# A change to a kernel

A Trainium2 kernel in raw Bass. Each change is traced through the code before it is run; then its result is given, and at the end why.

## The inputs

From the reference program:

~~~python
D_MODEL = 1024
BATCH = 1
SEQ = 256
DEPTH = 2
N_A = DEPTH // 2
N_B = DEPTH - N_A
N_DENSE = (DEPTH + 1) // 2
N_MOE = DEPTH // 2
GLA_HEADS = 4
GLA_DK = D_MODEL // 2 // GLA_HEADS
GLA_DV = D_MODEL // GLA_HEADS
GLA_QK = GLA_HEADS * GLA_DK
GLA_V = GLA_HEADS * GLA_DV
GLA_GATE_RANK = 16
GLA_GATE_NORM = 16.0
GLA_CHUNK = 64
GLA_IN = 2 * GLA_QK + GLA_V + GLA_GATE_RANK + GLA_V
SB_HEADS = 8
SB_HEAD_DIM = D_MODEL // SB_HEADS
SB_BLOCK = 128
FFN_DIM = 2816
N_EXPERTS = 8
TOP_K = 2
EXPERT_DIM = 3584
RMS_EPS = 1e-6
HEAD_DIM = 64
A_HEADS = 16
A_WIDTH = A_HEADS * HEAD_DIM
DILATED_PAIRS = ((128, 1), (512, 4), (2048, 16))
B_HEADS = D_MODEL // (2 * HEAD_DIM)
B_QK_WIDTH = 2 * B_HEADS * HEAD_DIM
B_V_DIM = 2 * HEAD_DIM
B_WIDTH = B_HEADS * B_V_DIM
IN_WIDTHS = (A_WIDTH, A_WIDTH, A_WIDTH, A_WIDTH,
             B_QK_WIDTH, B_QK_WIDTH, B_WIDTH, B_WIDTH,
             D_MODEL, D_MODEL)
IN_TOTAL = sum(IN_WIDTHS)
ROPE_THETA = 500000.0
ROPE_DIM = HEAD_DIM // 4
def setup_inputs(seed=0):
    out = dict(first_inputs(seed))
    for name, value in second_inputs(seed + 1).items():
        if name != "x":
            out[name + "_2"] = value
    return out
def setup_inputs(seed=0):
    import zlib
    import numpy as np
    out = dict(_drawn_inputs(seed))
    spreads = {}
    factors = {'norm_w_2': 3.996, 'lambda_k1_2': 3.127, 'subln_w_2': 8.0}
    for name, (base, spread) in spreads.items():
        noise = np.random.default_rng([zlib.crc32(name.encode()), seed]).standard_normal(out[name].shape)
        drawn = base * np.exp(spread * noise) if base else spread * noise
        out[name] = jnp.asarray(drawn.astype(out[name].dtype))
    for name, factor in factors.items():
        out[name] = (out[name] * factor).astype(out[name].dtype)
    return out
~~~

## The kernel

This version passes the check below. Parts that the changes do not touch are left out, as marked.

~~~python
import math
from contextlib import ExitStack, nullcontext
import concourse.bass as bass
from concourse import mybir
F32 = mybir.dt.float32
F32R = mybir.dt.float32r
I32 = mybir.dt.int32
ALU = mybir.AluOpType
ACT = mybir.ActivationFunctionType
AX = mybir.AxisListType.X
P = 128
D = 1024
S = 256
TT = S // P
KC = D // P
EPS = 1e-6
SUB_EPS = 1e-5
GLA_H, GLA_DK, GLA_DV, GLA_C, GLA_RANK = 4, 128, 256, 64, 16
# ... lines 19 to 24 left out
N_PAIRS = N_EXPERTS // 2
FC = 256
FFN_STEPS = FFN_DIM // FC
# ... lines 28 to 36 stand in the diff
A_H, A_HD = 16, 64
B_H, B_HD = 8, 64
NEG = -1e30
# ... lines 40 to 51 left out
G_HEAD = G_BGATE + GLA_H
# ... lines 53 to 62 left out
def room(ctx, nc, name, shape, dt=F32):
    tensor = ctx.enter_context(nc.sbuf_tensor(name, shape, dt))
    rest = -(-(-math.prod(shape[1:]) // 8) * 32) % LINE
    if rest:
        ctx.enter_context(nc.sbuf_tensor(name + "_rest", [P, rest // 4], F32))
    return tensor
class Sem:
    def __init__(self, nc, ctx, name):
        self.sem = ctx.enter_context(nc.semaphore(name))
        self.base = 0
# ... lines 73 to 76 left out
class Sems:
    def __init__(self, K, names):
        self.of = {}
        for n in names:
            shared = names[n] if isinstance(names, dict) else n
            if shared not in K.sems:
                K.sems[shared] = Sem(K.nc, K.ctx, shared)
            self.of[n] = K.sems[shared]
# ... lines 85 to 91 left out
class Stream:
    def __init__(self, nc, ctx, prefix, high, low):
        self.nc, self.ctx, self.prefix, self.high, self.low = nc, ctx, prefix, high, low
        self.rounded = ctx.enter_context(nc.semaphore(prefix + "rounded"))
        self.split = ctx.enter_context(nc.semaphore(prefix + "split"))
        self.rounded_first = ctx.enter_context(nc.semaphore(prefix + "rounded_first"))
        self.split_first = ctx.enter_context(nc.semaphore(prefix + "split_first"))
        self.used = ctx.enter_context(nc.semaphore(prefix + "used"))
        self.landing = {}
        self.landed = {}
        self.last = {}
        self.tiles = []
        self.parts = {}
        self.issued = 0
        self.cursor = {"act": 0, "dve": 0}
        self.taken = 0
        self.slot = 0
        self.first_half = None
        self.unsplit = 0
    def splits(self, number):
        return number - self.unsplit
    def sem(self, slot):
        if slot not in self.landing:
            self.landing[slot] = self.ctx.enter_context(self.nc.semaphore(f"{self.prefix}landed_{slot}"))
# ... lines 116 to 124 left out
        self.last[name] = n
# ... lines 126 to 128 left out
    def ahead(self):
# ... lines 130 to 147 left out
    def round_tile(self, act, place, memory, landed, value, before, first_half=None):
# ... lines 149 to 183 left out
def build(nc, I, out, stop=None, cap=CAP):
    with ExitStack() as ctx:
        K = Core()
        K.nc, K.I, K.ctx, K.cap = nc, I, ctx, cap
        K.block = ctx.enter_context(nc.Block())
        def sb(name, shape, dt=F32):
            return room(ctx, nc, name, shape, dt)
        K.h = sb("h", [P, TT, D])
        K.xT = (sb("xT_high", [P, KC, S], F32R), sb("xT_low", [P, KC, S], F32R))
        K.xn = sb("xn", [P, TT, D])
        K.ring = sb("ring", [P, RING, SLOT])
        high, low = sb("w_high", [P, SPLIT, SLOT], F32R), sb("w_low", [P, SPLIT, SLOT], F32R)
        K.consts = sb("consts_sb", [P, N_CONST])
        K.stat, K.sums, K.sums2 = sb("stat", [P, 4, TT]), sb("sums", [P, 2, TT]), sb("sums_again", [P, 2, TT])
        K.rstd, K.rstd1 = sb("rstd", [P, TT]), sb("rstd_first", [P, TT])
        K.bank = [ctx.enter_context(nc.psum_tensor(f"bank{i}", [P, 512], F32)) for i in range(8)]
        K.W = Stream(nc, ctx, "w_", high, low)
        K.s_x00, K.s_x01, K.s_half, K.s_x1, K.s_ident, K.s_consts, K.s_out = (ctx.enter_context(nc.semaphore(n)) for n in ("x_loaded_00", "x_loaded_01", "first_half_landed", "x_loaded_1", "ident_loaded", "consts_loaded", "out_stored"))
        K.mm, K.evac_act, K.evac_dve = (Sem(nc, ctx, n) for n in ("matmul", "evac_act", "evac_dve"))
        K.norm = {n: Sem(nc, ctx, n) for n in ("sumsq", "var", "std", "rstd", "xT_psum", "xT_high", "xT_low", "rowed", "sumsq2", "chain_norm", "std2",
                                               "h_scaled", "scaled_first", "scaled")}
        K.norm["chain"] = K.norm["chain_norm"]
        K.wr = tuple(sb("route_w_" + n, [P, KC, N_EXPERTS], F32R) for n in ("high", "low"))
        K.s_wr_high, K.s_wr_low = (ctx.enter_context(nc.semaphore("route_w_" + n)) for n in ("rounded", "rest"))
        K.gains_twice = sb("gains_twice", [P, KC])
        K.s_twice = ctx.enter_context(nc.semaphore("gains_twice"))
        K.w_router = sb("w_router", [P, KC, N_EXPERTS])
        K.s_router = ctx.enter_context(nc.semaphore("moe_router_loaded"))
        K.s_rows = ctx.enter_context(nc.semaphore("rows_loaded"))
        K.s_rowed = ctx.enter_context(nc.semaphore("rows_times_norm"))
        K.row_of_norm, K.row_last = sb("row_of_norm", [P, D]), sb("row_last", [P, D])
        K.lam_in = sb("lam_in", [P, 2, 4, B_HD])
        K.sems = {}
# ... lines 217 to 221 left out
        K.hy = K.sems
        K.const = lambda name: K.consts[:, C_AT[name][0]:C_AT[name][0] + C_AT[name][1]]
        K.ident = K.const("ident")
        K.gains = K.const("gains")
        K.slots = [(i, K.ring[:, i, :]) for i in range(RING)]
        before_hybrid = ctx.enter_context(ExitStack())
        wide = room(before_hybrid, nc, "ring_wide", [P, RING_WIDE - RING, SLOT], F32)
        K.slots_wide = K.slots + [(RING + i, wide[:, i, :]) for i in range(RING_WIDE - RING)]
        K.put = nc.dram_tensor("expert_rows", (TT * S, D), F32).ap()
        K.s_put = ctx.enter_context(nc.semaphore("rows_put"))
# ... lines 232 to 313 left out
def plan_proj(K, name, n, slots, head=False, given=0):
    at = list(range(K.W.taken, K.W.taken + given))
# ... lines 316 to 324 left out
    I, wide = K.I, K.slots_wide
    K.t_gla = plan_proj(K, "gla_in_tiles", 6, wide, True)
    K.t_gla_out = plan_proj(K, "gla_out_tiles", 2, wide, True)
    K.t_ffn = {u: K.W.plan(wide, tile_parts(I["ffn_tiles"][i])) for i, u in enumerate(step_order(FFN_STEPS))}
    K.t_sb = [K.W.plan(wide, tile_parts(I["sb_in_tiles"][2 * SB_BLOCKS[j][0] + half])) for j, half in tile_order(6, True)]
    K.t_sb_out = plan_proj(K, "sb_out_tiles", 2, wide, True)
    K.t_moe = len(K.W.tiles)
# ... lines 332 to 337 left out
class Turn:
    def __init__(self, K, targets, banks, ready, second=None):
        self.K, self.targets, self.banks, self.ready, self.nt = K, targets, banks, ready, len(targets)
        self.second = second
        self.base = {}
        for name, n in (("sumsq", 4), ("var", 1), ("std", 1), ("rstd", 1), ("xT_psum", 4), ("xT_high", 8 * self.nt), ("xT_low", 8 * self.nt)):
            sem = K.norm[name]
            self.base[name] = sem.base
            sem.close(n)
# ... lines 347 to 359 left out
        K = self.K
# ... lines 361 to 369 left out
    def act(self, act, n, ts=range(TT)):
        K = self.K
        for j, (_, dst) in enumerate(self.targets):
            for t in ts:
# ... lines 374 to 377 left out
                for c in range(4):
                    ins = K.nc.scalar.activation(self.piece(dst[0], n, t, c), self.bank(n, t, c)[:, c * P:(c + 1) * P], ACT.Copy,
                                                 scale=self.gain(j, n, c))
# ... lines 381 to 383 left out
        K = self.K
# ... lines 385 to 396 left out
        K = self.K
# ... lines 398 to 409 left out
        self.K.nc.vector.scalar_tensor_tensor(out=self.K.stat[:, 0, :], in0=self.K.sums[:, 0, :], scalar=EPS * D, in1=self.K.sums[:, 1, :],
                                              op0=ALU.add, op1=ALU.add).then_inc(self.K.norm["var"].sem, 1)
# ... lines 412 to 417 left out
class LastNorm(Turn):
    def __init__(self, K, ready, row):
        self.row = row
        Turn.__init__(self, K, [], (), ready)
        for name, n in (("rowed", 3), ("scaled_first", 2), ("scaled", 2)):
            sem = K.norm[name]
            self.base[name] = sem.base
    def times_row(self, dve, n, ts=range(TT)):
        K = self.K
# ... lines 427 to 434 left out
        K = self.K
# ... lines 436 to 440 left out
        K = self.K
        self.wait(dve, "rowed", 2)
        K.nc.vector.tensor_scalar(K.h[:, 1, 0:512], K.h[:, 1, 0:512], K.rstd[:, 1:2], None, ALU.mult).then_inc(K.norm["scaled"].sem, 1)
        K.nc.vector.scalar_tensor_tensor(out=K.h[:, 1, 512:D], in0=K.h[:, 1, 512:D], scalar=K.rstd[:, 1:2], in1=self.row[:, 512:D],
                                         op0=ALU.mult, op1=ALU.mult).then_inc(K.norm["scaled"].sem, 1)
class TurnTwice(Turn):
    def __init__(self, K, targets, banks, ready, row, second):
        Turn.__init__(self, K, targets, banks, ready, second)
        self.row, self.two = row, {}
        for name, n in (("rowed", 4), ("sumsq2", 4), ("chain", 6), ("std2", 1), ("h_scaled", 4)):
            sem = K.norm[name]
            self.base[name] = sem.base
            sem.close(n)
    def times_row(self, dve, n):
        K = self.K
# ... lines 456 to 461 left out
        K = self.K
# ... lines 463 to 467 left out
        K, n = self.K, 0
# ... lines 469 to 484 left out
        K = self.K
# ... lines 486 to 502 left out
        K = self.K
# ... lines 504 to 508 left out
    first = [(0, 0), (1, 0), (0, 1), (1, 1)] if head else [(0, 0), (0, 1), (1, 0), (1, 1)]
    return first + [(j, half) for j in range(2, n) for half in range(2)]
def project(K, blocks, lhs, dst=None, head=None, tail=None, lhs_ready=(), target=lambda j: 0, between=None, begun=0):
    nc, W = K.nc, K.W
    n, first = len(blocks), W.taken
# ... lines 514 to 516 left out
    add = dst is None
# ... lines 518 to 602 left out
def block_half(nc, bank, lhs, W, place, t, half, pe, number, turned=None, closed=False):
# ... lines 604 to 609 left out
        last = matmul3(nc, bank[:], tuple(x[:, kk, t * P:(t + 1) * P] for x in lhs), W.operand(place, slice(k * 512, (k + 1) * 512)),
                       start=(kk == 0), stop=(kk == KC - 1 or closed and k == 3), skip_group_check=closed)
    return last
def transposes(nc, K, bank, srcs, width=P):
    for j, src in enumerate(srcs):
        last = nc.tensor.transpose(bank[:, j * width:(j + 1) * width], src, K.ident)
    return last
def gla(K, head):
    nc, W, B = K.nc, K.W, K.bank
    first, first_out = K.t_gla[0], K.t_gla_out[0]
# ... lines 620 to 622 left out
    with ExitStack() as ctx:
        def sb(name, shape):
            return room(ctx, nc, name, shape, F32)
        def sem(name):
            return K.ctx.enter_context(nc.semaphore(name))
# ... lines 628 to 1044 left out
def ffn(K, head):
    nc, W, B = K.nc, K.W, K.bank
    N, first = FFN_STEPS, W.taken
    W.taken += 3 * N
    number = K.t_ffn
# ... lines 1050 to 1204 left out
        def sb(name, shape):
            return room(ctx, nc, name, shape, F32)
# ... lines 1207 to 1553 left out
class ExpertSems:
    def __init__(self, nc, ctx, prefix, stream, first, value, scattered_before, put=0, splits=None, free=None, hh_at=None, unsplit=None, memory=None):
        (self.sel, self.gath, self.xh, self.xg, self.silu, self.hid, self.tp, self.hh, self.hT, self.ya, self.yv, self.gps,
         self.gst, self.sc, self.add, self.half) = (
            ctx.enter_context(nc.semaphore(prefix + n)) for n in
            ("chosen", "gathered", "x_rounded", "x", "silu", "hidden", "hiddenT_psum", "hiddenT_rounded", "hiddenT", "y_act",
             "y_dve", "gateT_psum", "gateT", "scattered", "added", "y_half"))
        self.stream, self.first = stream, first
        self.value = value
        self.scattered_before = scattered_before
        self.put = put
        self.splits, self.free, self.hh_at, self.unsplit, self.memory = splits, free, hh_at, unsplit, memory
# ... lines 1566 to 1575 stand in the diff
            self.seq = [(kind, sum(k == kind for k in kinds[:i])) for i, kind in enumerate(kinds)]
        else:
# ... lines 1578 to 1592 stand in the diff
    STEPS = 2 * N
    order = step_order(STEPS)
    PER = len(order)
    number = {u: i for i, u in enumerate(order)}
# ... lines 1597 to 1603 stand in the diff
    done, slot_of, previous = [0.0], [None] * len(transfers), [None] * len(transfers)
    for u in range(len(transfers)):
        done.append(done[-1] + (FEW_TILE if narrow_at(u) else WIDE_TILE))
    free_at = lambda u: done[u + 1] if narrow_at(u) else done[max(0, u - SPLIT + 1)] + WIDE_TILE
    last_in = {}
    for v, u in enumerate(transfers):
        if v <= MOE_RING:
            slot = (CYCLE + (ONCE,))[v]
        elif v < PAIRS * PER:
# ... lines 1613 to 1619 left out
    with ExitStack() as ctx:
        def sb(name, shape, dt=F32):
            return room(ctx, nc, "moe_" + name, shape, dt)
# ... lines 1623 to 1625 left out
        posm = sb("slot_of", [P, TT, E + 2])
        gate = sb("gate", [P, TT, E + 2])
        table = sb("table", [1, 2 * E + 1], I32)
        by_place = sb("by_place", [P, 5 * TT * E])
        ahead = sb("ahead", [P, TT, E, E])
        placed = {n: by_place[:, i * TT * E:(i + 1) * TT * E].rearrange("p (t e) -> p t e", t=TT) for i, n in enumerate(("slot_of", "gate", "slot_over"))}
        placed_rows = by_place[:, 3 * TT * E:].rearrange("p (t e c) -> p t e c", t=TT, e=E)
# ... lines 1633 to 1644 stand in the diff
        picked = weighted[:, :, 0:E * E].rearrange("p t (n e) -> p t n e", n=E)
        summed = sb("gate_summed", [P, S])
        rows = K.xn
        xg = K.xT
        sg = sb("silu", [P, 2, FC])
        hid = sb("hidden", [P, 2, FC])
        hT = (sb("hiddenT_high", [P, 2, 2 * P], F32R), sb("hiddenT_low", [P, 2, 2 * P], F32R))
        with ExitStack() as same_place:
            stage = room(same_place, nc, "moe_stage", [P, TT, D])
# ... lines 1654 to 1662 left out
        runs = [None] * len(transfers)
# ... lines 1664 to 1681 left out
        def narrow_tile(n, u):
            n, u = over_tile(n, u)
            return n < PAIRS and rounds[n].narrow(order[u][1])
        split_tiles, last_at, made_splits, made_free = 0, {}, {}, {}
        for n in range(PAIRS + 1):
            for u in range(PER if n < PAIRS else SPLIT):
                at = n * PER + u
                made_splits[n, u] = first + split_tiles + (0 if narrow_tile(n, u) else 1)
                made_free[n, u] = last_at.get(at % SPLIT, first + at - SPLIT + 1)
                if not narrow_tile(n, u):
# ... lines 1692 to 1698 stand in the diff
        first_sel = K.sems["roped"]
        few_gathered, few_ready = K.sems["q_out"], K.sems["k_out"]
        def make_few_sel(dve):
            dve.wait_ge(experts_placed.sem, experts_placed.at(1))
            for t in range(TT):
                ins = nc.vector.tensor_scalar(sel[:, t, P:].rearrange("p (h n) -> p h n", h=2), slot_numbers[:, 0:FEW].unsqueeze(1).broadcast_to([P, 2, FEW]),
# ... lines 1705 to 1712 left out
        def few_gathered_act(act):
            act.wait_ge(few_gathered.sem, few_gathered.at(1))
            nc.scalar.activation(x_few.rearrange("p k n -> p (k n)"), B[2][:], ACT.Copy).then_inc(few_ready.sem, 1)
        def make_sel(dve, G, pair, slot_numbers, slot_of, first=False, r=plain):
            for t in range(TT):
                for q in range(1 if first else 2):
                    to, numbers = sel[:, t, q * P:(q + 1) * P], slot_numbers
                    if q and r.few:
                        to = to.rearrange("p (h n) -> p h n", h=2)
                        numbers = slot_numbers[:, 0:FEW].unsqueeze(1).broadcast_to([P, 2, FEW])
                    ins = nc.vector.tensor_scalar(to, numbers, slot_of[:, t, bass.ds(r.place(pair, q), 1)], None, ALU.is_equal)
                if t == 0 and first:
                    ins.then_inc(first_sel.sem, 1)
            ins.then_inc(G.sel, 1)
        GATHERED = (2, 3, 7, 6)
        def gather(pe, G, n, turned, width=2 * P, before=plain):
            pe.wait_ge(G.sel, n + 1)
            pe.wait_ge(K.s_xn, TT)
            for g, b in enumerate(GATHERED):
                if g == 1 and before.few:
                    pe.wait_ge(G.ya, 2 * before.place(n - 1, 1) + 2)
# ... lines 1734 to 1742 left out
        def gathered_act(act, G, n, narrow=False):
            for g, b in enumerate(GATHERED):
                act.wait_ge(G.gath, 4 * n + g + 1)
                if not narrow:
                    nc.scalar.activation(pair_of(xg[0], g), B[b][:], ACT.Copy).then_inc(G.xh, 1)
# ... lines 1748 to 1753 left out
                nc.scalar.activation(x_few[:, 2 * g:2 * g + 2, :], bank[:, :, P:P + FEW], ACT.Copy).then_inc(G.xh, 1)
        def gathered_dve(dve, G, n, narrow=False):
            for g, b in enumerate(GATHERED):
                dve.wait_ge(G.xh, 4 * n + g + 1)
                if not narrow:
                    nc.vector.tensor_tensor(pair_of(xg[1], g), B[b][:], pair_of(xg[0], g).bitcast(F32), ALU.subtract).then_inc(G.xg, 1)
# ... lines 1760 to 1779 stand in the diff
        def rest_of_tile(dve, G, n, u):
            at = G.first + u
            G.stream.rest_of_tile(dve, at % SPLIT, G.memory(n, u), G.splits(n, u))
        def turn_bank(s):
            return B[4][:, 0:S] if s == STEPS - 1 else B[6][:, (s % 2) * S:(s % 2 + 1) * S]
        def pe_run(pe, G, n, pair, first_step, late, put=(False, False), beside={}, r=plain):
            F = G.stream
            def few_gate_up(s, half):
                u = number["guB" if half else "guA", s]
                if half == 0:
                    if r.seq[s][1] == 0:
                        pe.wait_ge(*((G.xh, 4 * n + 4) if n else (few_ready.sem, few_ready.at(1))))
                    if s >= 2:
                        pe.wait_ge(G.hid, n * STEPS + s - 1)
# ... lines 1794 to 1801 left out
            def few_down(s):
                u, c = number["dn", s], r.seq[s][1]
                pe.wait_ge(*G.value(u, n))
                pe.wait_ge(G.hT, n * STEPS + s + 1)
# ... lines 1806 to 1813 left out
            def gate_up(s, half):
# ... lines 1815 to 1820 left out
                elif half == 0 and s >= 2:
                    pe.wait_ge(G.hid, n * STEPS + s - 1)
# ... lines 1823 to 1829 left out
            def turn(s):
                pe.wait_ge(G.hid, n * STEPS + s + 1)
                transposes(nc, K, turn_bank(s), [hid[:, s % 2, f * P:(f + 1) * P] for f in range(1 if r.narrow(s) else 2)]).then_inc(G.tp, 1)
            def down(s, halves=(0, 1)):
# ... lines 1834 to 1836 left out
                pe.wait_ge(G.hT, n * STEPS + s + 1)
# ... lines 1838 to 1848 left out
            def turn_sel(q):
                if G.scattered_before(r.place(n, q)):
                    pe.wait_ge(G.add, 4 * G.multiplied(n * 2 + q))
                pe.wait_ge(G.hid, n * STEPS + r.at[q, r.turn_at])
                last = transposes(nc, K, B[7], [weighted[:, t, :] for t in range(TT)])
                last.then_inc(G.gps, 1)
            def row_and_gate(q):
                if pair == 0:
                    pe.wait_ge(experts_placed.sem, experts_placed.at(2))
                pe.wait_ge(G.hid, n * STEPS + r.at[q, r.put_at[q]])
# ... lines 1859 to 1862 left out
            for s in range(STEPS):
# ... lines 1864 to 1868 left out
                gate_up(s, 1)
                if s == 0:
                    first_step()
# ... lines 1872 to 1877 stand in the diff
                    down(s - 1, (1,))
                elif s == STEPS - 1:
                    late()
                    turn(s)
                    down(s - 1)
                elif s:
                    down(s - 1)
                q, c = r.seq[s]
                if put[q] and c == r.put_at[q]:
# ... lines 1887 to 1890 left out
        def act_run(act, G, n, last_tile, late, put=(False, False), beside={}, r=plain):
            def used(kind, s):
                return n * PER + (G.first + number[kind, s] + 1)
# ... lines 1894 to 1896 left out
            def turned(s):
                act.wait_ge(G.tp, n * STEPS + s + 1)
                if s >= 2:
                    act.wait_ge(G.stream.used, used("dn", s - 2))
                if r.narrow(s):
                    nc.scalar.activation(hT_few[:, s % 2, :], turn_bank(s)[:, 0:P], ACT.Copy).then_inc(G.hT, 1)
                    return
                nc.scalar.activation(hT[0][:, s % 2, :], turn_bank(s), ACT.Copy).then_inc(G.hh, 1)
            def finished(q):
                m = r.place(n, q)
                act.wait_ge(G.half, m + 1)
                if put[q]:
                    if m >= 2:
                        act.wait_ge(K.s_put, 16 * (m - 1))
                    to, gate_of = stage[:, m % 2, :], slot_gates[:, q:q + 1]
                    if r.few and q:
                        act.wait_ge(G.stream.used, used("dn", r.last[q]))
                        nc.scalar.activation(to[:, 0:512], B[3][:], ACT.Copy, scale=gate_of).then_inc(G.ya, 2)
                        return
                    nc.scalar.activation(to[:, 0:512], B[0][:], ACT.Copy, scale=gate_of).then_inc(G.ya, 1)
                    act.wait_ge(G.stream.used, used("dn", r.last[q]))
                    nc.scalar.activation(to[:, 512:], B[1][:], ACT.Copy, scale=gate_of).then_inc(G.ya, 1)
# ... lines 1919 to 1924 stand in the diff
                nc.scalar.activation(y[0][:, 0:512], B[0][:], ACT.Copy, scale=slot_gates[:, q:q + 1]).then_inc(G.ya, 1)
                act.wait_ge(G.stream.used, used("dn", r.last[q]))
                nc.scalar.activation(y[0][:, 512:], B[1][:], ACT.Copy, scale=slot_gates[:, q:q + 1]).then_inc(G.ya, 1)
            for s in range(STEPS):
                q, c = r.seq[s]
                for done in range(2):
                    if s == r.last[done] + 2:
                        finished(done)
# ... lines 1933 to 1936 left out
                if put[q] and c == r.put_at[q] + 1:
                    act.wait_ge(G.gst, r.place(n, q) + 1)
                    nc.scalar.activation(slot_gates[:, q:q + 1], B[7][:, 1:2], ACT.Copy)
                if not put[q] and c == r.turn_at + 1:
                    act.wait_ge(G.gst, r.place(n, q) + 1)
                    nc.scalar.activation(summed[:], B[7][:, 0:S], ACT.Copy, accum_out=slot_gates[:, q:q + 1])
                split(number["guA", s])
                act.wait_ge(G.stream.used, used("guB", s))
                if s >= 2:
                    act.wait_ge(G.hid, n * STEPS + s - 1)
                gates = FC // 2 if r.narrow(s) else FC
                nc.scalar.activation(sg[:, s % 2, 0:gates], B[4 + s % 2][:, 0:gates], ACT.Silu).then_inc(G.silu, 1)
# ... lines 1949 to 1958 left out
        def dve_run(dve, G, n, pair, last_tile, first_step, third_step, late, put=(False, False), rows_in={}, r=plain):
# ... lines 1960 to 1966 left out
                nc.vector.tensor_tensor(hT[1][:, s % 2, :], turn_bank(s), hT[0][:, s % 2, :].bitcast(F32), ALU.subtract).then_inc(G.hT, 1)
            def weigh(q):
                for t in range(TT):
# ... lines 1970 to 1975 stand in the diff
                    nc.vector.scalar_tensor_tensor(out=y[1][:, cols], in0=B[half][:], scalar=slot_gates[:, q:q + 1], in1=y[0][:, cols].bitcast(F32),
                                                   op0=ALU.mult, op1=ALU.subtract).then_inc(G.yv, 1)
# ... lines 1978 to 1983 stand in the diff
                if s == 0:
                    first_step()
# ... lines 1986 to 1992 stand in the diff
                dve.wait_ge(G.silu, n * STEPS + s + 1)
                if s >= 2:
                    dve.wait_ge(G.tp, n * STEPS + s - 1)
                gates = FC // 2 if r.narrow(s) else FC
                nc.vector.tensor_tensor(hid[:, s % 2, 0:gates], sg[:, s % 2, 0:gates], B[4 + s % 2][:, gates:2 * gates], ALU.mult).then_inc(G.hid, 1)
                if s == STEPS - 1 and late is None:
                    turned(s)
                split(number["guB", s])
                if s == STEPS - 1 and late is not None:
                    late()
                    turned(s)
                if s:
                    split(number["dn", s - 1])
                q, c = r.seq[s]
                if put[q] and c == r.put_at[q]:
                    m = r.place(n, q)
                    dve.wait_ge(G.gps, m + 1)
                    if r.narrow(s):
                        nc.vector.scalar_tensor_tensor(out=row_of[:, m:m + 1], in0=B[7][:, 0:1], scalar=2.0, in1=K.const("row_at")[:, 4:5],
                                                       op0=ALU.mult, op1=ALU.add).then_inc(G.gst, 1)
                    else:
# ... lines 2014 to 2020 stand in the diff
                finished(r.second)
            split(number["dn", STEPS - 1])
        def rows_and_gates(dve):
            def then(ins):
                ins.then_inc(K.sems["chain"].sem, 1)
                K.sems["chain"].close(1)
                dve.wait_ge(K.sems["chain"].sem, K.sems["chain"].base)
            flat = lambda x: x.rearrange("p t e -> p (t e)")
            nc.vector.tensor_copy(row_gate[:, :, :, 1], gate[:, :, 0:E])
            then(nc.vector.tensor_tensor_scan(flat(count[:, 0]), K.const("count_on"), flat(chosen[:]), 0.0, ALU.mult, ALU.add))
            then(nc.vector.tensor_tensor(count[:, 1], count[:, 0], chosen[:], ALU.subtract))
            then(nc.vector.scalar_tensor_tensor(out=count[:, 0], in0=count[:, 1], scalar=float(S), in1=posm[:, :, 0:E], op0=ALU.mult, op1=ALU.subtract))
# ... lines 2033 to 2036 left out
        def place_experts(pool):
# ... lines 2038 to 2047 left out
            by_places(placed["slot_of"], posm[:, :, 0:E])
            pool.sem_inc(experts_placed.sem, 1)
            count_overflows(then)
            pool.wait_ge(rows_numbered.sem, rows_numbered.at(1))
            by_places(placed["gate"], gate[:, :, 0:E])
            for c in range(2):
                by_places(placed_rows[:, :, :, c], row_gate[:, :, :, c])
            then(nc.gpsimd.tensor_copy(placed["slot_over"][:, :, 0:E], placed["slot_of"][:, :, 0:E]))
# ... lines 2056 to 2062 stand in the diff
            nc.vector.tensor_tensor(hv, stage[:, t, half * 512:(half + 1) * 512], hv, ALU.add).then_inc(summed_rows.sem, 1)
        def add_block(dve, k, t):
            for half in range(2):
                add_rows(dve, k, t, half)
        add_at = lambda dve: {ROWS_AT[k] + t: (lambda k=k, t=t: add_block(dve, k, t)) for k in range(2) for t in range(TT)}
# ... lines 2068 to 2074 left out
        with nullcontext(K.block) as block:
            @block.gpsimd
            def _(pool):
                pool.wait_ge(K.s_ident, 80)
                place_experts(pool)
                for m in range(PUT):
                    pool.wait_ge(G.gst, m + 1)
                    pool.wait_ge(G.ya, 2 * m + 2)
                    if m:
                        pool.wait_ge(K.s_put, 16 * m)
                    to, rows_from, rows_to = (K.put.rearrange("r (h c) -> (r h) c", h=2), stage[:, m % 2, 0:512], 2 * TT * S) if m in NARROW else (K.put, stage[:, m % 2, :], TT * S)
# ... lines 2086 to 2088 left out
            def _(sync):
                def load(pair, u, src):
                    memory, name, _ = runs[pair * PER + u]
                    if previous[pair * PER + u] is None:
                        sync.dma_start(memory, src).then_inc(W.landing[name], 16)
                        return
                    n, v = divmod(previous[pair * PER + u], PER)
                    if narrow_tile(n, v):
                        sync.wait_ge(W.used, first + n * PER + v + 1)
                    else:
                        sync.wait_ge(W.split, made_splits[n, v])
                    sync.dma_start(memory, src).then_inc(W.landing[name], 16)
                W.issue(sync, first + EARLY)
                sync.wait_ge(K.sems["head_var"].sem, experts_numbered)
                for pair in range(PAIRS):
                    placed_expert = [0 if m == 1 else sync.value_load(table[0:1, E + 1 + m:E + 2 + m], min_val=0, max_val=E - 1) for m in range(2 * pair, 2 * pair + 2)]
                    for v in range(pair * PER if pair else EARLY, (pair + 1) * PER):
# ... lines 2106 to 2110 left out
                        if pair == PAIRS - 1 and u in [number["guA", ROWS_AT[k]] for k in range(2)]:
# ... lines 2112 to 2114 left out
                            else:
                                sync.wait_ge(K.s_put, 16 * PUT)
                            for t in range(TT):
                                rows_at = (k * TT + t) * P
                                sync.dma_start(stage[:, t, :], K.put[rows_at:rows_at + P, :]).then_inc(K.s_router, 16)
                for u in range(SPLIT):
                    load(PAIRS, u, next_tile(K, u))
                overflows["SP"] = overflowing(K, sync, table)
            @block.tensor
            def _(pe):
                gather(pe, G, 0, None, P)
                for pair in range(PAIRS):
# ... lines 2127 to 2133 stand in the diff
                for t in range(TT):
                    last = block_half(nc, B[t], K.xT, W, (first + PAIRS * PER) % SPLIT, t, 0, pe, G.splits(PAIRS, 0),
                                      lambda pair: tail.operand(pe, 0, t, 0, pair), closed=True)
                last.then_inc(W.used, 1)
            @block.scalar
            def _(act):
                gathered_act(act, G, 0, True)
                W.prepare(act, "act", first + SPLIT)
                for pair in range(PAIRS):
                    if pair == 1:
                        overflows["ACT"] = overflowing(K, act, table)
                    act_run(act, G, pair, *((PER + SPLIT, lambda: gathered_act(act, G, pair + 1, rounds[pair + 1].few)) if pair < PAIRS - 1 else (PER + 1, None)),
                            put=is_put(pair), beside={} if pair else {rounds[0].at[1, 0] - 1: few_gathered_act}, r=rounds[pair])
# ... lines 2147 to 2192 left out
def moe_overflow(K, tail, overflows, table, order, number, slots, run0, before, memory_after, make_sel, gather, gathered_act, gathered_dve, scatter, scattered,
                 round_tile, rest_of_tile, pe_run, act_run, dve_run):
    nc, PAIRS, PER = K.nc, N_PAIRS, len(order)
# ... lines 2196 to 2205 left out
    finished = K.ctx.enter_context(nc.semaphore("over_finished"))
# ... lines 2207 to 2218 left out
    with nullcontext(K.block) as block:
# ... lines 2220 to 2257 left out
        def _(act):
            def body(pair, n):
# ... lines 2260 to 2264 left out
                act.wait_ge(finished, n + 1)
                act.sem_inc(left, 1)
            def after():
                act.wait_ge(again_landed, 16 * SPLIT)
                for u in range(SPLIT):
                    nc.scalar.activation(F.high[:, (K.W.taken + u) % SPLIT, :], memory_after[u], ACT.Copy).then_inc(again_high, 1)
                for t in range(TT):
                    act.wait_ge(again_landed, 16 * SPLIT + t + 1)
                    for c in range(4):
                        last = nc.scalar.activation(tail.piece(K.xT[0], 0, t, c), tail.bank(0, t, c)[:, c * P:(c + 1) * P], ACT.Copy,
                                                    scale=tail.gain(0, 0, c))
# ... lines 2276 to 2278 left out
        def _(dve):
            def body(pair, n):
# ... lines 2281 to 2287 left out
                dve.sem_inc(finished, 1)
            def after():
# ... lines 2290 to 2292 left out
                for t in range(TT):
                    dve.wait_ge(again_high, SPLIT + t + 1)
                    for c in range(4):
                        last = nc.vector.scalar_tensor_tensor(out=tail.piece(K.xT[1], 0, t, c), in0=tail.bank(0, t, c)[:, c * P:(c + 1) * P],
                                                              scalar=tail.gain(0, 0, c), in1=tail.piece(K.xT[0], 0, t, c).bitcast(F32),
# ... lines 2298 to 2310 stand in the diff
        ex = sb("exp", [P, TT, E])
        st = sb("stat", [P, 3, TT])
        ct = sb("counts", [P, 7, E])
        s_xn, v, K.s_table = (K.ctx.enter_context(nc.semaphore("route_" + n)) for n in
                                         ("rows", "chain", "table"))
        r = Sems(K, dict(matmuls="values", chosen="weights", shifted="silu", exp="exp"))
        K.s_xn = s_xn
        counted, tabled, numbered = K.sems["roped_b"], K.sems["chain_b"], K.sems["head_var"]
        with nullcontext(K.block) as block:
# ... lines 2320 to 2323 left out
            def _(pe):
# ... lines 2325 to 2345 left out
                pe.wait_ge(r["chosen"], r.at("chosen", 1))
# ... lines 2347 to 2354 left out
            def _(act):
# ... lines 2356 to 2360 left out
                for t in range(TT):
                    nc.scalar.activation(K.xn[:, t, :], K.xn[:, t, :], ACT.Copy, scale=K.rstd[:, t:t + 1]).then_inc(s_xn, 1)
# ... lines 2363 to 2438 left out
    def count_overflows(then):
# ... lines 2440 to 2461 left out
class Beside:
    def __init__(self, K, blocks, dst, banks, lhs=None, unscaled=()):
        self.K, self.first, self.n, self.dst, self.banks, self.unscaled = K, K.W.taken, len(blocks), dst, banks, unscaled
        self.lhs = lhs or [K.xT] * self.n
        assert blocks[0] == self.first
        K.W.taken += 2 * self.n
        self.act_before, self.dve_before = K.evac_act.base, K.evac_dve.base
# ... lines 2469 to 2478 left out
    def act(self, act, v):
        K, j = self.K, v // 2
        if v % 2:
            act.wait_ge(K.mm.sem, K.mm.at(j + 1))
            K.nc.scalar.activation(self.dst(j, 0), self.banks[0][:], ACT.Copy,
                                   scale=1.0 if j in self.unscaled else K.rstd[:, 0:1]).then_inc(K.evac_act.sem, 1)
# ... lines 2485 to 2508 left out
def hybrid(K, layer, head):
# ... lines 2510 to 2531 left out
    with ExitStack() as ctx:
        attention = ctx.enter_context(ExitStack())
        def sb(name, shape, dt=F32, ctx=attention):
            return room(ctx, nc, f"hy{layer}_{name}", shape, dt)
# ... lines 2536 to 2538 left out
        ya = tuple(sb(f"yaT_{half}", [P, KC, S], F32R, ctx) for half in ("high", "low"))
        kT, qT = sb("kT", [P, KC, S]), sb("qT", [P, KC, S])
        sc = sb("sc", [P, 2, 2, W3])
# ... lines 2542 to 2601 left out
        with nullcontext(K.block) as block:
# ... lines 2603 to 2668 left out
            def _(act):
                def exp(h):
                    for t, cols in PARTS:
                        wait(act, "masked", 2 * h + t + 1)
                        nc.scalar.activation(sc[:, h % 2, 0, cols], sc[:, h % 2, 0, cols], ACT.Exp, bias=nm[:, h % 2, 0, t:t + 1],
                                             scale=-1.0, accum_out=den[:, t, h:h + 1]).then_inc(E["exp"].sem, 1)
# ... lines 2675 to 2699 left out
            def _(dve):
# ... lines 2701 to 2704 left out
                def mask(h):
# ... lines 2706 to 2708 left out
                    for t, cols in PARTS:
                        nc.vector.tensor_tensor_reduce(out=sc[:, h % 2, 0, cols], in0=B[SCORE_BANK[h % 2]][:, cols], in1=K.const("dilneg")[:, cols],
                                                       scale=-(A_HD ** -0.5), scalar=3e38, op0=ALU.add, op1=ALU.min,
# ... lines 2712 to 2786 left out
        with nullcontext(K.block) as block:
# ... lines 2788 to 2830 left out
            def _(act):
                def exp(h):
                    for m in range(2):
                        for t, cols in PARTS:
                            wait(act, "masked", 4 * h + 2 * m + t + 1)
                            nc.scalar.activation(sc[:, h % 2, m, cols], sc[:, h % 2, m, cols], ACT.Exp, bias=nm[:, h % 2, m, t:t + 1],
                                                 scale=-1.0, accum_out=den2[:, h % 2, m, t:t + 1]).then_inc(E["exp"].sem, 1)
# ... lines 2838 to 2867 left out
            def _(dve):
# ... lines 2869 to 2872 left out
                def mask(h):
                    if h >= 2:
                        wait(dve, "weights", h - 1)
                    for m in range(2):
                        wait(dve, "score", 2 * h + m + 1)
                        for t, cols in PARTS:
                            nc.vector.tensor_tensor_reduce(out=sc[:, h % 2, m, cols], in0=B[m][:, cols], in1=K.const("causal")[:, cols],
                                                           scale=-(B_HD ** -0.5), scalar=3e38, op0=ALU.add, op1=ALU.min,
# ... lines 2881 to 3186 left out
~~~

## The check

Each version is built for the chip and then run in the instruction-level simulator with its race detector on. The run must end, and the outputs must be finite and agree with the reference within bounds. A version can fail by a data race, a semaphore race, a deadlock, NaN or inf, wrong values, a read of memory that it has not written, or a refusal by the build. The simulator fills memory that was never written with NaN and refuses most reads of bytes that still belong to an earlier tile.

## Change 1, to the kernel above

~~~diff
--- before.py
+++ after.py
@@ -28,9 +28,10 @@
 MOE_STEPS = EXPERT_DIM // FC
 CAP = P
 FEW = P // 2
-RANK_AT = (4, 0, 2, 5, 1, 6, 3, 7)
-NARROW = (0, 2, 4, 6)
-FEW_BY = {0: 24, 2: 24, 4: 24, 6: 18}
+RANK_AT = (4, 0, 2, 5, 1, 6, 7, 3)
+NARROW = (0, 2, 4, 7)
+FEW_BY = {0: 24, 2: 24, 4: 24}
+LAST_ROUND = (0, 0, 1) * 7 + (1,) * 7
 LEAD = 2
 NORM_AT = 24
 EARLY = 14
@@ -1566,10 +1567,13 @@
     def multiplied(self, m):
         return m - self.put if self.put else m
 class Round:
-    def __init__(self, few_by=None, lead=0):
+    def __init__(self, few_by=None, lead=0, kinds=None):
         N = MOE_STEPS
-        self.few = few_by is not None
-        if self.few:
+        self.few = few_by is not None or kinds is not None
+        self.few_last = kinds is not None
+        if self.few_last:
+            self.seq = [(kind, sum(k == kind for k in kinds[:i])) for i, kind in enumerate(kinds)]
+        elif self.few:
             span = few_by - lead
             done = [i * N // span for i in range(span + 1)]
             kinds = [0] * lead + [done[i + 1] - done[i] for i in range(span)] + [0] * (2 * N - few_by)
@@ -1578,15 +1582,17 @@
             self.seq = [(i // N, i % N) for i in range(2 * N)]
         self.at = {step: i for i, step in enumerate(self.seq)}
         self.last = [self.at[q, N - 1] for q in range(2)]
-        self.second = 0 if self.few else 1
+        self.second = 0 if self.few and not self.few_last else 1
         self.turn_at = 5 if self.few else 2
+        self.weigh_at = (1, 3 if self.few_last else 1)
         self.put_at = (8, 4) if lead else (6, 6)
-        assert not self.few or self.at[1, self.put_at[1]] < self.at[0, self.put_at[0]]
+        assert not self.few or self.few_last or self.at[1, self.put_at[1]] < self.at[0, self.put_at[0]]
     def narrow(self, s):
         return self.few and self.seq[s][0] == 1
     def place(self, n, q):
-        return n * 2 + (1 - q if self.few else q)
+        return n * 2 + (1 - q if self.few and not self.few_last else q)
 SCATTERED = ((6, 0, 0), (7, 1, 0), (2, 0, 1), (3, 1, 1))
+SCATTERED_INSIDE = ((0, 0, 0), (2, 1, 0), (1, 0, 1), (7, 1, 1))
 def moe(K, head):
     nc, W, B = K.nc, K.W, K.bank
     E, N, PAIRS = N_EXPERTS, MOE_STEPS, N_PAIRS
@@ -1597,7 +1603,7 @@
     assert PER % SPLIT == 0
     LATE = [slot for slot in CYCLE if slot >= SPLIT]
     LAST = PAIRS * PER - 2 * len(LATE)
-    rounds = [Round(FEW_BY.get(2 * n), 0 if n else LEAD) for n in range(PAIRS)]
+    rounds = [Round(FEW_BY.get(2 * n), 0 if n else LEAD, LAST_ROUND if n == PAIRS - 1 else None) for n in range(PAIRS)]
     narrow_at = lambda u: u < PAIRS * PER and rounds[u // PER].narrow(order[u % PER][1])
     early = [u for u in range(PER) if not narrow_at(u)][:EARLY]
     transfers = early + [u for u in range(PAIRS * PER + SPLIT) if u not in early]
@@ -1633,12 +1639,15 @@
         place_of = ahead[:, 0]
         sel = sb("sel", [P, TT, 2 * P])
         selT = sb("selT", [P, S], F32R)
+        with ExitStack() as same_place:
+            logitsT = room(same_place, nc, "route_logitsT", [E, S], F32)
+        selT_few = sb("selT_few", [P, S])
         slot_gates = sb("slot_gates", [P, 2])
         chosen = sb("chosen", [P, TT, E])
         count = sb("count", [P, 2, TT, E])
         row_gate = sb("row_and_gate", [P, TT, E, 2])
         row_of = sb("row_of_slot", [P, E], I32)
-        PUT = E - 1
+        PUT = E - 2
         summed_rows = K.sems["score"]
         rows_summed = summed_rows.at(4 * TT)
         weighted = sb("sel_weighted", [P, TT, P])
@@ -1692,7 +1701,7 @@
                     split_tiles += 1
                     last_at[at % SPLIT] = first + at + 1
         wide_steps = [sum(not rounds[i // STEPS].narrow(i % STEPS) for i in range(n)) for n in range(PAIRS * STEPS + 1)]
-        G = ExpertSems(nc, K.ctx, "moe_", W, first, lambda u, n: (W.landing[runs[n * PER + u][1]], runs[n * PER + u][2]), lambda m: m > PUT, PUT,
+        G = ExpertSems(nc, K.ctx, "moe_", W, first, lambda u, n: (W.landing[runs[n * PER + u][1]], runs[n * PER + u][2]), lambda m: False, PUT,
                        splits=lambda n, u: made_splits[over_tile(n, u)], free=lambda n, u: made_free[over_tile(n, u)], hh_at=lambda n, s: wide_steps[n * STEPS + s + 1], unsplit=narrow_tile, memory=lambda n, u: runs[n * PER + u][0])
         is_put = lambda pair: tuple(rounds[pair].place(pair, q) < PUT for q in range(2))
         slot_numbers = K.const("slots")
@@ -1760,20 +1769,27 @@
                     continue
                 nc.vector.tensor_tensor(xg[1][:, 2 * g:2 * g + 2, 0:P], B[b][:].rearrange("p (k n) -> p k n", k=2)[:, :, 0:P],
                                         xg[0][:, 2 * g:2 * g + 2, 0:P].bitcast(F32), ALU.subtract).then_inc(G.xg, 1)
-        def scatter(pe, G, m):
+        def scatter(pe, G, m, to=SCATTERED):
             pe.wait_ge(G.gst, m + 1)
-            for b, t, half in SCATTERED:
+            for b, t, half in to:
                 pe.wait_ge(G.yv, 2 * G.multiplied(m) + half + 1)
                 for i in range(2):
                     last = nc.tensor.matmul(B[b][:], selT[:, t * P:(t + 1) * P], y[i][:, half * 512:(half + 1) * 512], start=(i == 0), stop=(i == 1))
                 last.then_inc(G.sc, 1)
-        def scattered(dve, G, m):
-            for i, (b, t, half) in enumerate(SCATTERED):
+        def scatter_few(pe, G, m):
+            pe.wait_ge(G.add, 4)
+            pe.wait_ge(G.ya, 2 * m + 1)
+            pe.wait_ge(G.yv, 3)
+            for b, t, half in SCATTERED:
+                nc.tensor.matmul(B[b][:], selT_few[FEW * half:FEW * (half + 1), t * P:(t + 1) * P], stage[FEW * half:FEW * (half + 1), 0, 0:512],
+                                 start=True, stop=True).then_inc(G.sc, 1)
+        def scattered(dve, G, m, to=SCATTERED):
+            for i, (b, t, half) in enumerate(to):
                 dve.wait_ge(G.sc, 4 * G.multiplied(m) + i + 1)
                 hv = K.h[:, t, half * 512:(half + 1) * 512]
                 nc.vector.tensor_tensor(hv, B[b][:], hv, ALU.add).then_inc(G.add, 1)
         experts_numbered = K.sems["head_var"].at(1)
-        count_overflows = route(K, posm, gate, chosen, table, ahead, place_of, head, lambda dve: make_sel(dve, G, 0, slot_numbers[:, 0:P], posm, True))
+        count_overflows = route(K, posm, gate, chosen, table, ahead, place_of, logitsT, head, lambda dve: make_sel(dve, G, 0, slot_numbers[:, 0:P], posm, True))
         def round_tile(act, G, n, u):
             at = G.first + u
             G.stream.round_tile(act, at % SPLIT, G.memory(n, u), *G.value(u % PER, n + u // PER), G.free(n, u))
@@ -1872,6 +1888,9 @@
                 if s == N + 1 and not put[0] and not r.few:
                     pe.wait_ge(G.hT, n * STEPS + N + 1)
                     scatter(pe, G, n * 2)
+                if r.few_last and s == r.last[0] + 3:
+                    pe.wait_ge(G.gst, 2 * n + 2)
+                    scatter(pe, G, 2 * n, SCATTERED_INSIDE)
                 if s == STEPS - 1 and late is None:
                     down(s - 1, (0,))
                     turn(s)
@@ -1919,6 +1938,12 @@
                     return
                 if G.scattered_before(r.place(n, q)):
                     act.wait_ge(G.sc, 4 * G.multiplied(r.place(n, q)))
+                if r.few_last and q:
+                    act.wait_ge(G.sc, 4)
+                    act.wait_ge(G.silu, n * STEPS + r.at[q, r.turn_at + 1] + 1)
+                    act.wait_ge(G.stream.used, used("dn", r.last[q]))
+                    nc.scalar.activation(stage[:, 0, 0:256], B[3][:, 0:256], ACT.Copy, scale=slot_gates[:, q:q + 1]).then_inc(G.ya, 1)
+                    return
                 if G.put:
                     act.wait_ge(summed_rows.sem, rows_summed)
                 act.wait_ge(G.silu, n * STEPS + r.at[q, r.turn_at + 1] + 1)
@@ -1970,6 +1995,11 @@
                     nc.vector.tensor_scalar(weighted[:, t, :], sel[:, t, q * P:(q + 1) * P], placed["gate"][:, t, bass.ds(r.place(pair, q), 1)], None, ALU.mult)
             def finished(q):
                 dve.wait_ge(G.silu, n * STEPS + r.at[q, r.turn_at + 1] + 1)
+                if r.few_last and q:
+                    dve.wait_ge(G.sc, 4)
+                    dve.wait_ge(G.stream.used, G.first + n * PER + number["dn", r.last[q]] + 1)
+                    nc.vector.tensor_scalar(stage[:, 0, 256:512], B[3][:, 256:512], slot_gates[:, q:q + 1], None, ALU.mult).then_inc(G.yv, 1)
+                    return
                 for half in range(2):
                     cols = slice(512 * half, 512 * (half + 1))
                     dve.wait_ge(G.ya, 2 * r.place(n, q) + half + 1)
@@ -1978,6 +2008,10 @@
             for s in range(STEPS):
                 if s == N + 1 and not put[0] and not r.few:
                     finished(0)
+                if r.few_last and s == r.last[0] + 3:
+                    finished(0)
+                if r.few_last and s == r.last[0] + 4:
+                    scattered(dve, G, 2 * n, SCATTERED_INSIDE)
                 if s:
                     turned(s - 1)
                 split(number["guA", s])
@@ -1986,7 +2020,7 @@
                 if s == N + 1 and not put[0] and not r.few:
                     scattered(dve, G, n * 2)
                 q, c = r.seq[s]
-                if c == 1 and not put[q]:
+                if c == r.weigh_at[q] and not put[q]:
                     weigh(q)
                 if s in rows_in:
                     rows_in[s]()
@@ -2014,7 +2048,7 @@
                         nc.vector.tensor_tensor(row_of[:, m:m + 1], B[7][:, 0:1], K.const("row_at")[:, 2:3], ALU.add).then_inc(G.gst, 1)
                 if not put[q] and c == r.turn_at:
                     dve.wait_ge(G.gps, r.place(n, q) + 1)
-                    nc.vector.tensor_scalar(selT[:], B[7][:, 0:S], 0.0, None, ALU.is_gt).then_inc(G.gst, 1)
+                    nc.vector.tensor_scalar((selT_few if r.few_last and q else selT)[:], B[7][:, 0:S], 0.0, None, ALU.is_gt).then_inc(G.gst, 1)
                 if s == r.at[r.second, r.put_at[r.second] if put[r.second] else r.turn_at]:
                     third_step()
             if not put[r.second]:
@@ -2056,7 +2090,7 @@
             for m in NARROW:
                 ins = nc.gpsimd.tensor_scalar(placed["slot_over"][:, :, m:m + 1], placed["slot_of"][:, :, m:m + 1], float(CAP - FEW), None, ALU.add)
             ins.then_inc(experts_placed.sem, 1)
-        ROWS_AT = {0: 22, 1: 26}
+        ROWS_AT = {0: 8, 1: 13}
         def add_rows(dve, k, t, half):
             dve.wait_ge(K.s_router, 16 + 32 * (k + 1))
             hv = K.h[:, t, half * 512:(half + 1) * 512]
@@ -2127,7 +2161,7 @@
                     pe_run(pe, G, pair, pair, lambda: None, (lambda: gather(pe, G, pair + 1, pair * STEPS + STEPS - 1, P + FEW, before=rounds[pair])) if pair < PAIRS - 1 else None,
                            put=is_put(pair), beside={} if pair else {rounds[0].at[1, 0] - 1: few_gather}, r=rounds[pair])
                 overflows["PE"] = overflowing(K, pe, table)
-                scatter(pe, G, E - 1)
+                scatter_few(pe, G, E - 1)
                 tail.pe(pe, 0)
                 for _ in range(2):
                     nc.tensor.matmul(B[1][:, 0:2 * P], K.const("ones"), slot_numbers, start=True, stop=True)
@@ -2298,13 +2332,12 @@
                                                               op0=ALU.mult, op1=ALU.subtract)
                     last.then_inc(again_low, 1)
             each(dve, overflows["DVE"], body, after)
-def route(K, posm, gate, ch, table, ahead, place_of, head, choose):
+def route(K, posm, gate, ch, table, ahead, place_of, lgT, head, choose):
     nc, B, E = K.nc, K.bank, N_EXPERTS
     with ExitStack() as ctx:
         def sb(name, shape):
             return room(ctx, nc, "route_" + name, shape, F32)
         lg = sb("logits", [P, TT, E])
-        lgT = sb("logitsT", [E, S])
         s_lgT = K.ctx.enter_context(nc.semaphore("route_logitsT"))
         tie = sb("tie", [P, TT, E, E])
         rank = sb("rank", [P, TT, E])
~~~

### Trace

1. The diff, hunk by hunk.
- Constants: `RANK_AT` swaps its last two entries, `NARROW` has 7 for 6, `FEW_BY` loses key 6, `LAST_ROUND` is new.
- `Round.__init__`: `few_last`, `seq` from `kinds`.
- `second`, `weigh_at`, `place`, the assert, `SCATTERED_INSIDE` (banks 0, 2, 1, 7).
- `rounds[3]` gets `LAST_ROUND`.
- `logitsT` [8, 256] is allocated and released, `selT_few` [128, 256] F32 follows; `PUT` 7 to 6.
- `scattered_before` becomes constant False.
- `scatter` and `scattered` take `to`; new `scatter_few` (stage, `selT_few`, banks 6, 7, 2, 3; `G.add`, `G.ya`, `G.yv`, `G.sc`).
- PE: mid-round scatter.
- ACT `finished(1)`: B[3] to `stage[:, 0, 0:256]`.
- DVE `finished(1)`: B[3] to `stage[:, 0, 256:512]`.
- DVE: `finished(0)` and `scattered` mid-round.
- `weigh` timing; target `selT_few`; `ROWS_AT` 8, 13; final `scatter_few`; `route` takes `lgT`.

2. Round 3 by hand. N = 3584/256 = 14, STEPS = 28, n = 3. Kind 0 sits at steps 0, 1, 3, 4, ..., 18, 19; kind 1 at 2, 5, ..., 20 (c = 0..6), then 21..27 (c = 7..13). `last` = [19, 27], `second` = 1, `place` = 6 + q, so place 7 is narrow, matching `NARROW`. `put` = (False, False). `turn_at` = 5: at[0,5] = 7, at[0,6] = 9, at[1,5] = 17, at[1,6] = 20. `weigh(0)` runs at step 1, `weigh(1)` at at[1,3] = 11. `multiplied(6)` = 0, `multiplied(7)` = 1.

3. Can `weigh(1)` overwrite `weighted` before `turn_sel(0)` reads it? DVE waits `G.gps` >= 7 at step 7, before step 11. `turn_sel(1)` waits `G.hid` for step 17, which DVE raises after step 11. Both directions are ordered. The call site of `turn_sel` (lines 1887 to 1890) is left out.

4. B[7], first use. Step 7: PE transposes, DVE reads after `G.gps` and raises `G.gst` to 7, ACT reads at step 9 after `act.wait_ge(G.gst, 7)`. With `scattered_before` False, does `turn_sel(1)` at step 17 overwrite B[7] unguarded? ACT's step-9 Silu follows the copy and raises `G.silu`; the Trainium skill, "PSUM — Partial Sum Buffer", states the ScalarE and VectorE queues are strict FIFO. The chain silu, hid reaches `pe.wait_ge(G.hid, n * STEPS + r.at[q, r.turn_at])`. The removed `G.add` wait guarded an earlier scatter, and none precedes step 17 now.

5. Mid-round scatter, step 19 + 3 = 22. ACT `finished(0)` at step 21 waits `rows_summed`, `G.half` >= 7, writes `y[0]`, `G.ya` goes 12 to 14 (six put places, 2 each). DVE `finished(0)` at step 22 waits `G.ya` >= 13, 14 and raises `G.yv` to 1, 2. PE waits `G.gst` >= 8 (DVE step 17), then `G.yv` >= 1 for B[0].
- B[0] is overwritten after `yv` 1, which follows both readers of B[0]. B[1] likewise after `yv` 2.
- B[7]: last read by ACT at step 20 (`summed`, at[1,6]). DVE's `finished(0)` itself waits only `G.silu` for step 9, but DVE step 20 waits `G.silu` >= 84 + 21 before it, and `G.ya` 13 comes from step 21, later on ACT than the step-20 copy. The write at `yv` 2 is ordered.
- B[2]: the gathered reads by ACT and DVE are covered by `G.xh` >= 16 and `G.xg` >= 16; any other role of B[2] in narrow steps would lie in the lines left out between 1794 and 1813. The printed narrow `finished` reads only B[3].

6. Deadlock around step 22? PE stands before `down(21)` waiting for `yv`. ACT's `finished(0)` needs `used("dn", 19)`, issued at step 20. DVE reaches step 22 after step 21, which needs Silu of step 21, hence `guB` 21, already issued. ACT runs `finished(0)` at the top of step 21, before that Silu, so `rows_summed` must come earlier: `add_at` keys are 8, 9, 13, 14, all before 21. The second row load waits on lines 2112 to 2114, left out; the first waits `K.s_put` >= 16 * 6, met once round 2 ends, and the pool loop runs m = 0..5. DVE `scattered` at step 23 waits `G.sc` 1..4, issued by PE at step 22. No cycle forms in the printed lines.

7. Final `finished(1)`. ACT waits `G.half` >= 8, `G.sc` >= 4, `used("dn", 27)`, and writes `stage[:, 0, 0:256]`, `G.ya` = 15. `scatter_few` with m = 7 waits `2 * m + 1` = 15, `G.yv` >= 3 (DVE's third increment), `G.add` >= 4. The counts agree. The increments of `G.half` in narrow downs are left out; the printed put branch waits on it for narrow places too.
- ACT and DVE both read B[3], columns 0:256 and 256:512, all 128 partitions. ACT waits on `G.sc`, `G.silu`, `used`; DVE waits on `G.silu`, `G.sc`, `used`. Neither waits for the other: no `dve.wait_ge(G.ya, ...)` precedes the `tensor_scalar`, since the branch returns before the loop that has it. Both are released by the same `used("dn", 27)`.
- The Trainium skill, "PSUM — Partial Sum Buffer", states that two engines on one bank and quadrant at once collide, a ScalarE read against a VectorE read included, and disjoint columns do not help. Elsewhere the kernel orders such pairs: `G.xh` before `gathered_dve`, `G.hh` in `turned`, `G.gst` for B[7].
- Is there an indirect order? On DVE the step-27 body runs `turned(27)`, which returns at once in a narrow step, and `split`, needing at most ACT's `split` of the same step, which ACT issues before `finished(1)`. ACT's `finished(1)` cannot fire in the loop (27 + 2 > 27) and is called in lines 1949 to 1958, left out, after `down(27)` by its own wait. No printed line orders the two reads: a bank conflict on B[3].

8. Stage reuse. `stage[:, 0]` was last read by DVE `add_rows` at step 13. ACT's `finished(0)` waited `rows_summed`, and DVE's `finished(0)` waited for `G.ya` 13 and 14, which ACT raises after that wait. The `G.sc` >= 4 waits cover `y`, whose placement near `same_place` is left out. Closed for stage itself.

9. `scatter_few` banks. B[3] is overwritten last, after `ya` 15 and `yv` 3. B[7] and B[2] after `G.add` >= 4. B[6] holds `turn_bank(26)`, read before `down(26)`. Operands for half 0 start at partition 0, for half 1 at partition 64, both operands alike, K = 64; the row tiles write different banks. `scatter_few` has no `G.gst` wait, but PE waited `G.gst` >= 8 at step 22. The final `scattered` waits `G.sc` 5..8, and `scatter_few` raises it 4 to 8.

10. `selT_few` shares bytes with `logitsT`. Route's use ends long before step 17 of round 3, and DVE writes all of `selT_few[:]` under its own name before PE reads it. `logitsT` is used after its context closed; how the builder treats that is not printed. Values: `make_sel` duplicates the 64 slots in both halves, so partitions 64..127 of `selT_few` and of the gate repeat the slots, matching B[3]'s second column half. `slot_gates[:, 1]` is written at step 20 and covered by `G.silu` >= 84 + 21.

11. Weighing. Semaphore counts, cycles and values close in the printed lines. The open item is step 7: ACT and DVE read B[3] on the same quadrants, released by the same increment, with no wait between them. The missing order exists on every schedule. The use of a released `logitsT` and any unseen role of B[2] rank below, as possibilities only. The forecast is a PSUM bank conflict, reported as a data race at the end of round 3.

Verdict before the run: it fails with a data race (chance of passing: 42 in 100).

### Result

The version failed with a data race.

~~~text
PsumBankConflict: PSUM bank conflict (core 0): DVE READ(bank3) and the earlier Activation READ(bank3) both use PSUM bank 3, partitions 0-31, and nothing orders them: the earlier instruction is Activation instruction #947 and engine DVE is only synchronized with Activation instructions through #946.
Prior Instruction I-11790 : ACT Activation wait:S[w_used]>=401 out=[dt.float32@moe_stage_set:[[2048, 128], [1, 256]]] in=[dt.float32@bank3_set:[[512, 128], [1, 256]], 0, dt.float32@moe_slot_gates_set+1:[[2, 128], [1, 1]], 0] func=ActivationFunctionType.Copy  update:S[moe_y_act]++1
Current Instruction I-13035 : DVE TensorScalarPtr wait:S[w_used]>=401 out=[dt.float32@moe_stage_set+256:[[2048, 128], [1, 256]]] in=[dt.float32@bank3_set+256:[[512, 128], [1, 256]], dt.float32@moe_slot_gates_set+1:[[2, 128], [1, 1]]] op0=AluOpType.mult reverse0=False op1=AluOpType.bypass reverse1=False apply_transpose=False is_tensor_scalar_addr=False is_scalar_tensor_tensor=False is_tensor_tensor_scan=False negate_second_output=False  update:S[moe_y_dve]++1
~~~

## Trying a fix

Step 7 of the trace found this fault: ACT I-11790 and DVE I-13035 read `bank3` after `w_used` 401, with DVE synchronized only through Activation #946, not #947. A repair can order the DVE read after ACT's `G.ya` increment, as the wide branch does.

~~~diff
--- before.py
+++ after.py
@@ -1999,4 +1999,5 @@
                     dve.wait_ge(G.sc, 4)
                     dve.wait_ge(G.stream.used, G.first + n * PER + number["dn", r.last[q]] + 1)
+                    dve.wait_ge(G.ya, 2 * r.place(n, q) + 1)
                     nc.vector.tensor_scalar(stage[:, 0, 256:512], B[3][:, 256:512], slot_gates[:, q:q + 1], None, ALU.mult).then_inc(G.yv, 1)
                     return
~~~

Place 7 gives a wait for 15, the value ACT's `finished(1)` raises after 14, so the read of `bank3` by DVE starts after the read by ACT ends. The ACT branch waits for nothing that DVE raises later among printed lines, and the old wide branch waited on `G.ya` at the same spot, so a cycle is unlikely. The remaining risk is a second fault behind the first, in the final scatter or the left-out roles of `B[2]`. Chance of passing: 77 in 100.

The patched version passed the check.

The run confirms that a wait of DVE on `G.ya` for 15 is enough and closes no cycle; the patched version was not run on a chip. The patch cures the fault: the read of columns 256:512 starts after ACT's copy has completed. It keeps the split over two engines and gives up the overlap of its two halves. An ACT wait on `G.yv` could order the same pair the other way round; no run tested that.

## Why change 1 failed

The deciding rule is in the Trainium skill, "PSUM — Partial Sum Buffer": two engines must not touch one bank and 32-partition quadrant at once, read against read included, even at disjoint columns. Before the change, ACT alone copied the narrow place's `B[3][:]` into `stage`, and the `G.ya` wait ordered each half of `B[0]` and `B[1]` for the wide one.

On a chip the two reads could collide (not run): that page reports a collision error and mostly wrong data for colliding readers.

The trace in hindsight. Step 7 decided it and holds. Two details elsewhere are off, and neither touches the forecast. Step 3 has `turn_sel(1)` wait for the `G.hid` of step 17, but the count 84 + 17 is met by the increment of step 16, which still follows step 11. Step 4 speaks of a removed `G.add` wait that guarded an earlier scatter, but `lambda m: m > PUT` with `PUT` = 7 holds for none of the places 0 to 7, so the version before took no such wait here either. The round table, `G.ya` = 15, `G.yv` = 3 and 84 + 21 recount correctly. Steps 3, 5, 6, 7 and 8 rested partly on left-out lines: the `turn_sel` call, the role of `B[2]`, the second row load, the `G.half` increments, ACT's last `finished` call, the place of `y`. The build accepted the released `logitsT`, since the run reached round 3. The patched version keeps `logitsT` and `SCATTERED_INSIDE` with `B[2]`, so neither lesser doubt fails the check.

To carry over. When a change splits the evacuation of one PSUM bank by columns between ScalarE and VectorE, check that semaphores order the two reads, directly or through a chain of waits. A shared wait on the producing matmul does not order them, and reads of disjoint columns of the same bank and quadrant still collide when they overlap in time.
